# A change to a kernel

A Trainium2 kernel in Tile. Each change is traced through the code before it is run; then its result is given, and at the end why.

## The inputs

From the reference program:

~~~python
D_MODEL = 1024
BATCH = 1
SEQ = 1024
DEPTH = 1
CHUNK = 64
Q_BLOCK = 128
A_HEADS = 8
A_HEAD_DIM = 64
A_WIDTH = A_HEADS * A_HEAD_DIM
KV_LATENT = 128
IDX_HEADS = 8
IDX_DIM = 64
TOPK_MAX = 256
B_HEADS = 8
B_HEAD_DIM = 64
B_WIDTH = B_HEADS * B_HEAD_DIM
W_LORA = 64
A_LORA = 64
G_LORA = 128
D_FF = 4 * D_MODEL
RMS_EPS = 1e-6
GN_EPS = 64e-5
N_IN_A = A_WIDTH + KV_LATENT + IDX_HEADS * IDX_DIM + IDX_DIM + IDX_HEADS
N_IN_B = 3 * B_WIDTH + W_LORA + A_LORA + G_LORA
N_IN = N_IN_A + N_IN_B
MIX_WIDTH = A_WIDTH + B_WIDTH
kernel_name = 'hybrid_dsa_rwkv7_adaln_block'
_first_inputs = setup_inputs
~~~

The reference program's inputs, by name, type and shape:

~~~text
x: float32 [1, 1024, 1024]
c: float32 [1, 1024]
w_ada: float32 [1, 1024, 6144]
b_ada: float32 [1, 6144]
g_mix: float32 [1, 1024]
g_ffn: float32 [1, 1024]
w_in: float32 [1, 1024, 3016]
g_q: float32 [1, 64]
g_k: float32 [1, 64]
g_kv: float32 [1, 128]
w_uk: float32 [1, 128, 8, 64]
w_uv: float32 [1, 128, 8, 64]
mu_shift: float32 [1, 1792]
w0: float32 [1, 512]
w2: float32 [1, 64, 512]
a0: float32 [1, 512]
a2: float32 [1, 64, 512]
g2: float32 [1, 128, 512]
k_k: float32 [1, 512]
k_a: float32 [1, 512]
r_k: float32 [1, 8, 64]
ln_w: float32 [1, 512]
ln_b: float32 [1, 512]
w_out: float32 [1, 1024, 1024]
w_ff1: float32 [1, 1024, 4096]
w_ff2: float32 [1, 4096, 1024]
~~~

## The kernel

This version passes the check below. Parts that the changes do not touch are left out, as marked.

~~~python
import concourse.bass as bass
import concourse.tile as tile
from concourse import mybir
F32 = mybir.dt.float32
F32R = mybir.dt.float32r
BF16 = mybir.dt.bfloat16
I32 = mybir.dt.int32
AF = mybir.ActivationFunctionType
ALU = mybir.AluOpType
AX = mybir.AxisListType
PSUM = bass.MemoryType.PSUM
S = 1024
D = 1024
HALF = 512
FF = 4096
TOPK = 256
NEG = -1.0e30
EM05 = 0.6065306597126334
RMS_EPS = 1e-6
GN_EPS = 64e-5
LB = 1
SB = 2
UB = 4
OFF_B = 1224
C_Q, C_LAT, C_QI, C_KI = 0, 512, 640, 1152
PC = {}
_n = 0
for _name, _w in (("g_mix", 8), ("g_ffn", 8), ("b_ada", 48), ("c", 8), ("mu", 14), ("k_k", 4), ("k_a", 4),
                  ("r_k", 4), ("ln_w", 4), ("ln_b", 4), ("a0", 4), ("g_q", 1), ("g_k", 1), ("g_kv", 1)):
    PC[_name] = (_n, _w)
    _n += _w
NPC = _n
CC = {}
# ... lines 34 to 38 left out
NCC = _n
def make_consts():
    import numpy as np
    c = np.zeros((128, NCC), np.float32)
    def put(name, a):
        o, w = CC[name]
        c[:, o:o + w] = a
# ... lines 46 to 48 left out
    same = p[:, None] // 64 == p[None, :] // 64
# ... lines 50 to 70 left out
    put("cdiag", cd)
    return c
MARKS, MK = [], [None]
def body(tc, I, out, dbg=None):
    nc = tc.nc
    V, G, A, T = nc.vector, nc.gpsimd, nc.scalar, nc.tensor
    from contextlib import ExitStack
    ctx = ExitStack()
    def mmul(out, lhsT, rhs, start=True, stop=True, **kw):
        r = T.matmul(out, lhsT, rhs, start=start, stop=stop, **kw)
        if MK[0]:
            MARKS.append((MK[0], int(r.ins.name.split("-")[1])))
            MK[0] = None
        return r
    def mark(n):
        MK[0] = n
    cst = ctx.enter_context(tc.tile_pool(name="cst", bufs=1))
    per = ctx.enter_context(tc.tile_pool(name="per", bufs=1))
    wp = ctx.enter_context(tc.tile_pool(name="wp", bufs=2))
    hp = ctx.enter_context(tc.tile_pool(name="hp", bufs=1))
    dp_cm = tc.tile_pool(name="dp", bufs=1)
    dp = dp_cm.__enter__()
    pm = ctx.enter_context(tc.tile_pool(name="pm", bufs=1, space=PSUM))
    BANKS = dict(mm=2, dx=1, f=2, c=2, o=1)
    def pst(tag):
        return pm.tile([128, 512], F32, name="ps_" + tag, tag=tag, bufs=BANKS[tag])
    con = cst.tile([128, NCC], F32, name="con")
    prm = cst.tile([128, NPC], F32, name="prm")
    nc.sync.dma_start(prm, I["prm"])
    nc.sync.dma_start(con, I["con"])
    def C(name, a=0, b=None):
        o, w = CC[name]
        return con[:, o + a:o + (w if b is None else b)]
    def P(name, a=0, b=None):
        o, w = PC[name]
        return prm[:, o + a:o + (w if b is None else b)]
    ident = C("ident")
    ones128 = cst.tile([128, 128], F32, name="ones128")
    V.memset(ones128, 1.0)
    epsr = cst.tile([128, 1], F32, name="epsr")
    V.memset(epsr, RMS_EPS)
    epsg = cst.tile([128, 1], F32, name="epsg")
    V.memset(epsg, GN_EPS)
    dmat = cst.tile([128, 128], BF16, name="dmat")
    V.tensor_copy(dmat, C("dmat"))
    nsl = cst.tile([128, 8, 128], BF16, name="nsl")
    for h in range(8):
        G.tensor_scalar(nsl[:, h, :], ident, -2.0 * 2.0 ** -(h + 1), 1.0, ALU.mult, ALU.mult)
    omu = cst.tile([128, 14], F32, name="omu")
    V.tensor_scalar(omu, P("mu"), -1.0, 1.0, ALU.mult, ALU.add)
    oka = cst.tile([128, 4], F32, name="oka")
    V.tensor_scalar(oka, P("k_a"), -1.0, 1.0, ALU.mult, ALU.add)
    gqk = cst.tile([128, 1], F32, name="gqk")
    V.tensor_tensor(gqk, P("g_q"), P("g_k"), ALU.mult)
    V.tensor_scalar(gqk, gqk, 0.125, None, ALU.mult)
    w2a = cst.tile([65, 512], F32, name="w2a")
    nc.sync.dma_start(w2a[0:64], I["w2"])
    nc.sync.dma_start(w2a[64:65], I["w0"])
    a2w = cst.tile([128, 512], F32, name="a2w")
    nc.sync.dma_start(a2w[64:128], I["a2"])
    g2w = cst.tile([128, 512], F32, name="g2w")
    nc.sync.dma_start(g2w, I["g2"])
    mod = per.tile([128, 48], F32, name="mod")
    lastp = per.tile([128, 2, 14], F32, name="lastp")
    V.memset(lastp[:, 0, :], 0.0)
    Hst = [per.tile([128, 2, 64], F32, name=f"H{j}") for j in range(4)]
    for j in range(4):
        V.memset(Hst[j], 0.0)
    wn = [per.tile([128, 4, 8], F32, name=f"wn{i}") for i in range(2)]
# ... lines 140 to 142 left out
    rkvd = tc.dram_tile([12, 128, S], F32, name="rkvd")
    xwd = tc.dram_tile([128, S], F32, name="xwd")
    sgd = tc.dram_tile([128, S], F32, name="sgd")
    rnd = [tc.dram_tile([8, S], F32, name=f"rnd{i}") for i in range(3)]
    ssd = [tc.dram_tile([8, S], F32, name=f"ssd{i}") for i in range(3)]
    qid = tc.dram_tile([4, 128, S], F32, name="qid")
    kid = tc.dram_tile([64, S], F32, name="kid")
    vd = tc.dram_tile([S, 512], F32, name="vd")
    csil = cst.tile([128, 8, 32], F32, name="csil")
    V.memset(csil, 0.0)
    A.activation(csil[:, :, 0], P("c"), AF.Silu)
    g1 = per.tile([128, 16], F32, name="g1")
    def modulation(j, rp, bufs):
        mark('mod')
        pc = pst("dx")
        for nb in range(8):
            raw = rp.tile([128, 8, 128], F32, name="wraw", tag="wraw", bufs=bufs)
            col = j * 1024 + nb * 128
            nc.sync.dma_start(raw, I["w_ada"][:, col:col + 128].rearrange("(k p) n -> p k n", p=128))
            ps = pst("mm")
            for k in range(8):
                g = k % 4
                mmul(ps[32 * g:32 * g + 32, 0:128], csil[:, k, :], raw[:, k, :], start=(k < 4), stop=(k >= 4),
                     tile_position=(0, 32 * g))
            row = wp.tile([128, 128], F32, name="mrow", tag="mrow", bufs=2)
            A.copy(row, ps[:, 0:128])
            mmul(pc[:, nb:nb + 1], row, ones128[:, 0:1])
        V.tensor_tensor(mod[:, 8 * j:8 * j + 8], pc[:, 0:8], P("b_ada", 8 * j, 8 * j + 8), ALU.add)
    def mod_scale(n):
        sc = mod[:, 8:16] if n == 0 else mod[:, 32:40]
        gg = P("g_mix") if n == 0 else P("g_ffn")
        V.scalar_tensor_tensor(g1[:, 8 * n:8 * n + 8], sc, 1.0, gg, ALU.add, ALU.mult)
    def h_tiles(hp=hp):
        hh = hp.tile([128, 8, HALF], F32R, name="hh", tag="hh", bufs=1)
        hl = hp.tile([128, 8, HALF], F32R, name="hl", tag="hl", bufs=1)
        return hh, hl
    def norm_in(hf, xp, nb, tag):
        mark('norm%d' % hf)
        hh, hl = h_tiles()
        for tt in range(4):
            xin = xp.tile([128, D], F32, name="xin", tag="xin", bufs=nb)
            nc.sync.dma_start(xin, I["x"][hf * HALF + tt * 128:hf * HALF + tt * 128 + 128, :])
            jk = dp.tile([128, D], BF16, name="njk", tag="shy", bufs=2)
            ss = dp.tile([128, 2], F32, name="nss", tag="nss", bufs=2)
            A.activation(jk, xin, AF.Square, accum_out=ss[:, 0:1])
            A.activation(ss[:, 1:2], ss[:, 0:1], AF.Sqrt, scale=1.0 / D, bias=epsr)
            V.reciprocal(ss[:, 1:2], ss[:, 1:2])
            V.tensor_scalar(xin, xin, ss[:, 1:2], None, ALU.mult)
            for kk in range(2):
                ps = pst(tag)
                for k in range(4):
                    T.transpose(ps[:, k * 128:(k + 1) * 128], xin[:, (kk * 4 + k) * 128:(kk * 4 + k + 1) * 128], ident)
                v = xp.tile([128, 4, 128], F32, name="nv", tag="nv", bufs=nb)
                for k in range(4):
                    kx = kk * 4 + k
                    V.tensor_scalar(v[:, k, :], ps[:, k * 128:k * 128 + 128], g1[:, kx:kx + 1], mod[:, kx:kx + 1],
                                    ALU.mult, ALU.add)
                dst = (slice(None), slice(kk * 4, kk * 4 + 4), slice(tt * 128, tt * 128 + 128))
                A.copy(hh[dst], v)
                G.tensor_tensor(hl[dst], v, hh[dst].bitcast(F32), ALU.subtract)
        return hh, hl
    def load_xT(hf, xp):
        xT = xp.tile([128, 8, HALF], F32, name="xT", tag="xT", bufs=1)
        for tt in range(4):
            for kk in range(2):
                xin = xp.tile([128, HALF], F32, name="xin2", tag="s2", bufs=SB)
                row = hf * HALF + tt * 128
                nc.sync.dma_start(xin, I["x"][row:row + 128, kk * 512:kk * 512 + 512])
                ps = pst("dx")
                for k in range(4):
                    T.transpose(ps[:, k * 128:(k + 1) * 128], xin[:, k * 128:(k + 1) * 128], ident)
                A.copy(xT[:, kk * 4:kk * 4 + 4, tt * 128:tt * 128 + 128], ps.rearrange("p (k t) -> p k t", k=4))
        return xT
    def norm_T(xT, n, xp, hp):
        ps = pst("dx")
        for k in range(8):
            sq = xp.tile([128, HALF], F32, name="sq", tag="s2", bufs=SB)
            A.activation(sq, xT[:, k, :], AF.Square)
            g = k % 4
            mmul(ps[32 * g:32 * g + 32, :], ones128[:, 0:32], sq, start=(k < 4), stop=(k >= 4),
                 tile_position=(0, 32 * g))
        part = xp.tile([128, HALF], F32, name="part", tag="s2", bufs=SB)
        A.copy(part, ps)
        ps2 = pst("dx")
        mmul(ps2, C("sel"), part)
        rn = xp.tile([128, HALF], F32, name="rn", tag="rn", bufs=1)
        A.activation(rn, ps2, AF.Sqrt, scale=1.0 / D, bias=epsr)
        V.reciprocal(rn, rn)
        hh, hl = h_tiles(hp)
        for k in range(8):
            v = xp.tile([128, HALF], F32, name="hv", tag="s2", bufs=SB)
            V.tensor_tensor(v, xT[:, k, :], rn, ALU.mult)
            V.tensor_scalar(v, v, g1[:, 8 * n + k:8 * n + k + 1], mod[:, 24 * n + k:24 * n + k + 1], ALU.mult, ALU.add)
            A.copy(hh[:, k, :], v)
            V.tensor_tensor(hl[:, k, :], v, hh[:, k, :].bitcast(F32), ALU.subtract)
        return hh, hl
    def load_w(w, row0, nk, col0, M):
        raw = wp.tile([128, 8, 128], F32, name="wraw", tag="wraw", bufs=2)
        nc.sync.dma_start(raw[:, 0:nk, 0:M],
                          w[row0:row0 + nk * 128, col0:col0 + M].rearrange("(k p) n -> p k n", p=128))
        hi = wp.tile([128, 8, 128], F32R, name="whi", tag="whi", bufs=2)
        lo = wp.tile([128, 8, 128], F32R, name="wlo", tag="wlo", bufs=2)
        A.copy(hi[:, 0:nk, 0:M], raw[:, 0:nk, 0:M])
        G.tensor_tensor(lo[:, 0:nk, 0:M], raw[:, 0:nk, 0:M], hi[:, 0:nk, 0:M].bitcast(F32), ALU.subtract)
        return hi, lo
    def dense(w, row0, nk, col0, M, rh, rl):
        hi, lo = load_w(w, row0, nk, col0, M)
        ps = pst("mm")
        for k in range(nk):
            mmul(ps[0:M], hi[:, k, 0:M], rh(k), start=(k == 0), stop=False)
            mmul(ps[0:M], hi[:, k, 0:M], rl(k), start=False, stop=False)
            mmul(ps[0:M], lo[:, k, 0:M], rh(k), start=False, stop=(k == nk - 1))
        return ps
    def proj(hf, hT, col0, M):
        return dense(I["w_in"], 0, 8, col0, M, lambda k: hT[0][:, k, :], lambda k: hT[1][:, k, :])
    def shifted(hf, hT, mi, col0, dst=None):
        ps = proj(hf, hT, OFF_B + col0, 128)
        t1 = dp.tile([128, HALF], F32, name="sh1", tag="sh1", bufs=2)
        A.activation(t1, ps, AF.Identity, scale=omu[:, mi:mi + 1])
        y = dst if dst is not None else dp.tile([128, HALF], F32, name="shy", tag="shy", bufs=2)
        mu = P("mu", mi, mi + 1)
        V.scalar_tensor_tensor(y[:, 1:HALF], ps[:, 0:HALF - 1], mu, t1[:, 1:HALF], ALU.mult, ALU.add)
        V.scalar_tensor_tensor(y[:, 0:1], lastp[:, hf, mi:mi + 1], mu, t1[:, 0:1], ALU.mult, ALU.add)
        if hf == 0:
            A.copy(lastp[:, 1, mi:mi + 1], ps[:, HALF - 1:HALF])
        return y
    def stat(ps, src, j):
        mmul(ps[0:8, :], C("ind", 8 * j, 8 * j + 8), src, start=(j == 0), stop=(j == 3))
    def inverse(ps, i, sl, floor, scale, bias):
        st = dp.tile([8, HALF], F32, name="stt", tag="fsq", bufs=2)
        A.copy(st, ps[0:8, :])
        nc.sync.dma_start(ssd[i][:, sl], st)
        r = dp.tile([128, 32], F32, name="sti", tag="sti", bufs=2)
        nc.sync.dma_start(r, ssd[i][:, sl].rearrange("r (q n) -> r q n", n=32))
        A.activation(r, r, AF.Sqrt, scale=scale, bias=bias)
        if floor:
            V.tensor_scalar(r, r, floor, None, ALU.max)
        V.reciprocal(r, r)
        nc.sync.dma_start(rnd[i][:, sl].rearrange("r (q n) -> r q n", n=32), r)
    def spread(dst, i, j, sl):
        for h in range(2):
            nc.sync.dma_start(dst[h * 64:h * 64 + 64], rnd[i][2 * j + h:2 * j + h + 1, sl].to_broadcast([64, HALF]))
    def rwkv_proj(hf, hT):
        mark('bproj%d' % hf)
        sl = slice(hf * HALF, hf * HALF + HALF)
        pss = pst("dx")
        for i, nm in ((1, "k"), (0, "r"), (2, "v")):
            if i == 0:
                y = shifted(hf, hT, 0, 1536)
                A.activation(y[0:64], y[0:64], AF.Tanh)
                nc.sync.dma_start(xwd[:, sl], y)
                y = shifted(hf, hT, 1, 1664)
                A.activation(y, y, AF.Sigmoid)
                nc.sync.dma_start(sgd[:, sl], y)
            for j in range(4):
                y = shifted(hf, hT, 2 + i * 4 + j, i * 512 + j * 128)
                nc.sync.dma_start(rkvd[i * 4 + j, :, sl], y)
                if i == 1:
                    sq = dp.tile([128, HALF], F32, name="fsq", tag="fsq", bufs=2)
                    A.activation(sq, y, AF.Square, scale=P("k_k", j, j + 1))
                    stat(pss, sq, j)
            if i == 1:
                inverse(pss, 0, sl, 1e-12, 1.0, 0.0)
    def c3(x):
        return x.rearrange("p (c t) -> p c t", t=64)
    def flat(x):
        return x.rearrange("p a b -> p (a b)")
    def rwkv_feat(hf, j, L4, bd, gp, rp):
        mark('feat%d%d' % (hf, j))
        tw, xa, sg = L4
        sl = slice(hf * HALF, hf * HALF + HALF)
        def tmp(nm, tag=None, bufs=1):
            return rp.tile([128, HALF], F32, name=nm, tag=tag or nm, bufs=bufs)
        rT, kT = tmp("rT"), tmp("kT")
        v2 = rp.tile([128, 8, 2, 64], F32, name="v2", tag="v2", bufs=1)
# ... lines 318 to 321 left out
        KR, Lb = (gp.tile([128, 8, 2, 64], F32, name=n, tag=n, bufs=2) for n in ("KR", "Lb"))
        WC = gp.tile([128, 8], F32, name="WC", tag="WC", bufs=2)
        bvs = gp.tile([128, HALF], F32, name="bvs", tag="bvs", bufs=3)
        sig = rp.tile([128, 4, 128], F32, name="sig", tag="wincl", bufs=1)
        ps = pst("f")
# ... lines 327 to 336 left out
        A.activation(aT, pa, AF.Sigmoid, bias=P("a0", j, j + 1))
        kp = tmp("kp")
        A.activation(kp, aT, AF.Identity, scale=P("k_a", j, j + 1), bias=oka[:, j:j + 1])
# ... lines 340 to 351 left out
        A.activation(wi, pw, AF.Exp, scale=-EM05)
        A.activation(wr, pw, AF.Exp, scale=EM05)
# ... lines 354 to 362 left out
        BKs = rp.tile([128, 8, 2, 64], F32, name="BKs", tag="BKs", bufs=1)
        wcb = WC.unsqueeze(2).to_broadcast([128, 8, 64])
        G.tensor_tensor(BKs[:, :, 0, :], c3(Bh), wcb, ALU.mult)
        G.tensor_tensor(BKs[:, :, 1, :], c3(Kh), wcb, ALU.mult)
        return dict(KR=KR, Lb=Lb, WC=WC, bvs=bvs, Kh=Kh, BKs=BKs, v2=v2, **{n: t[j % len(t)] for n, t in bd.items()})
    def gram(src, KR, dst, tag):
        for u in (0, 4):
            pz = pst(tag)
            for c in range(4):
                cc = u + c
                for h in range(2):
                    r = slice(h * 64, h * 64 + 64)
                    mmul(pz[r, c * 128:c * 128 + 128], src[r, cc * 64:cc * 64 + 64], flat(KR[r, cc, :, :]),
                         tile_position=(h * 64, h * 64))
            V.tensor_tensor(dst[:, u:u + 4, :, :].rearrange("p a b c -> p a (b c)"),
                            pz.rearrange("p (a b) -> p a b", a=4),
                            C("zmask").unsqueeze(1).to_broadcast([128, 4, 128]), ALU.mult)
    def rwkv_feat2(hf, j, R, gp):
        R["Mt"] = Mt = gp.tile([128, 8, 2, 64], F32, name="Mt", tag="Mt", bufs=1)
        R["BKn"] = BKn = gp.tile([128, 8, 128], F32, name="BKn", tag="BKn", bufs=1)
        R["UV"] = UV = gp.tile([128, 8, 128], F32, name="UV", tag="UV", bufs=1)
        gram(R["Kh"], R["KR"], Mt, "c")
        for u in (0, 4):
# ... lines 386 to 388 left out
            pn3 = pn.rearrange("p (a b) -> p a b", a=4)
            A.copy(UV[64:128, u:u + 4, :], pn3[64:128])
            for h in range(2):
                r = slice(h * 64, h * 64 + 64)
                A.copy(R["Vbd"][r, u:u + 4, h, :], pn3[r, :, h * 64:h * 64 + 64])
        for u in (0, 4):
            pn = pst("c")
            for c in range(4):
                T.transpose(pn[:, c * 128:c * 128 + 128], flat(R["BKs"][:, u + c, :, :]), ident)
            A.copy(BKn[:, u:u + 4, :], pn.rearrange("p (a b) -> p a b", a=4))
    def rwkv_inv(hf, j, R, rp):
        mark('inv%d%d' % (hf, j))
        Lb, TT = R["Lb"], R["TT"]
        Ld = rp.tile([128, 8, 32], F32, name="Ld", tag="Ld", bufs=1)
        for qd in range(4):
            o = 32 * (qd % 2)
            r = slice(32 * qd, 32 * qd + 32)
            (A.copy if qd % 2 else V.tensor_copy)(Ld[r], Lb[r, :, 0, o:o + 32])
        Lu = rp.tile([128, 32, 32], F32, name="Lu", tag="Lu", bufs=1)
        V.transpose(Lu, Ld.rearrange("p u t -> p t u").unsqueeze(2).to_broadcast([128, 32, 4, 8]))
        Y = rp.tile([128, 32, 8], F32, name="Y", tag="Y", bufs=1)
        V.tensor_copy(Y.rearrange("p a b -> p (a b)"), C("yinit"))
        tmp = rp.tile([128, 128], F32, name="ytmp", tag="ytmp", bufs=1)
# ... lines 412 to 423 left out
        AT = rp.tile([128, 8, 32], F32, name="AT", tag="AT", bufs=1)
# ... lines 425 to 428 left out
        Gs = rp.tile([128, 8, 32], F32, name="Gs", tag="Gs", bufs=1)
        for u in range(8):
            for par in range(2):
                r0 = 64 * par
                mmul(pg[r0 + 32:r0 + 64, u * 32:u * 32 + 32], Lb[r0:r0 + 32, u, 0, 32:64], AT[r0:r0 + 32, u, :],
                     tile_position=(r0, r0 + 32))
        for par in range(2):
            r = slice(64 * par + 32, 64 * par + 64)
            A.copy(Gs[r].rearrange("p a b -> p (a b)"), pg[r, 0:256])
        pf = pst("c")
        for u in range(8):
            for par in range(2):
                r0 = 64 * par
                mmul(pf[r0:r0 + 32, u * 32:u * 32 + 32], Gs[r0 + 32:r0 + 64, u, :], TT[r0 + 32:r0 + 64, u, 32:64],
                     tile_position=(r0 + 32, r0))
        for par in range(2):
            r = slice(64 * par, 64 * par + 32)
            A.copy(TT[r, :, 32:64], pf[r, 0:256].rearrange("p (a b) -> p a b", b=32))
    def rwkv_chain(hf, j, R, rp):
        mark('chain%d%d' % (hf, j))
        KR, Lb, Mt, BKn, UV, Vbd, WC, TT = (R[n] for n in ("KR", "Lb", "Mt", "BKn", "UV", "Vbd", "WC", "TT"))
        H, Xb, Ub = Hst[j], R["Xb"], R["Ub"]
        On = rp.tile([128, 4, 2, 64], F32, name="On", tag="On", bufs=2)
        for c in range(8):
            px, pu, ph = pst("o"), pst("c"), pst("c")
            mmul(px[:, 0:128], flat(Mt[:, c, :, :]), flat(Vbd[:, c, :, :]), start=True, stop=False,
                 skip_group_check=True)
            mmul(px[:, 0:128], flat(KR[:, c, :, :]), flat(H), start=False, stop=False, skip_group_check=True)
            for h in range(2):
                V.tensor_copy(Xb[h * 64:h * 64 + 64, h, :], px[0:64, h * 64:h * 64 + 64])
            mmul(pu[0:64, 0:128], TT[:, c, :], flat(Xb))
            V.tensor_copy(UV[0:64, c, :], pu[0:64, 0:128])
            for h in range(2):
                A.copy(Ub[h * 64:h * 64 + 64, h, :], pu[0:64, h * 64:h * 64 + 64])
            mmul(ph[:, 0:128], BKn[:, c, :], UV[:, c, :])
            mmul(px[64:128, 0:128], Lb[:, c, 1, :], flat(Ub), start=False, stop=True, tile_position=(0, 64),
                 skip_group_check=True)
            for h in range(2):
                r = slice(h * 64, h * 64 + 64)
                V.scalar_tensor_tensor(H[r, h, :], H[r, h, :], WC[r, c:c + 1], ph[r, h * 64:h * 64 + 64],
                                       ALU.mult, ALU.add)
            p = (c % 2) * 64
            A.copy(On[p:p + 64, c // 2, :, :].rearrange("p b c -> p (b c)"), px[64:128, 0:128])
        return On
    def rwkv_out(hf, j, R, On, sg, rp):
        mark('rout%d%d' % (hf, j))
        O16 = On.rearrange("p a c d -> p (a c) d")
        st = rp.tile([128, 2, 8], F32, name="gst", tag="gst", bufs=2)
        V.tensor_reduce(st[:, 0, :], O16, AX.X, ALU.add)
        V.tensor_scalar(st[:, 0, :], st[:, 0, :], 1.0 / 64, None, ALU.mult)
        V.tensor_tensor(O16, O16, st[:, 0, :].unsqueeze(2).to_broadcast([128, 8, 64]), ALU.subtract)
        sq = rp.tile([128, 8, 64], F32, name="gsq", tag="gsq", bufs=1)
        A.activation(sq, O16, AF.Square)
        V.tensor_reduce(st[:, 1, :], sq, AX.X, ALU.add)
        A.activation(st[:, 1, :], st[:, 1, :], AF.Sqrt, scale=1.0 / 64, bias=epsg)
        V.reciprocal(st[:, 1, :], st[:, 1, :])
# ... lines 485 to 488 left out
        ob = rp.tile([128, HALF], F32, name="ob", tag="gsq", bufs=1)
        A.activation(ob, pn, AF.Identity, scale=P("ln_w", j, j + 1), bias=P("ln_b", j, j + 1))
# ... lines 491 to 495 left out
    def attn_proj(hf, hT):
# ... lines 497 to 499 left out
        def t2(nm, tag, bufs=2):
            return dp.tile([128, HALF], F32, name=nm, tag=tag, bufs=bufs)
        def stats(x, j, pss):
            s2 = t2("asq", "fsq")
            A.activation(s2, x, AF.Square)
            stat(pss, s2, j)
        def rescale(i, pss, gcol, dst):
            inverse(pss, i, sl, None, 1.0 / 64, epsr)
            for j in range(4):
                y = t2("ary", "shy")
                nc.sync.dma_start(y, dst(j))
                pb = t2("arb", "sh1")
                spread(pb, i, j, sl)
                if gcol is None:
                    V.tensor_tensor(y, y, pb, ALU.mult)
                else:
                    V.scalar_tensor_tensor(y, y, gcol, pb, ALU.mult, ALU.mult)
                nc.sync.dma_start(dst(j), y)
        ps = proj(hf, hT, C_KI, 72)
# ... lines 519 to 530 left out
        ps = proj(hf, hT, C_LAT, 128)
# ... lines 532 to 535 left out
        pc = pst("dx")
        mmul(pc, ones128, sq)
        rn = t2("arn", "arn", 1)
        A.activation(rn, pc, AF.Sqrt, scale=1.0 / 128, bias=epsr)
# ... lines 540 to 542 left out
        wkv = wp.tile([128, 2, 512], F32, name="wkv", tag="wraw", bufs=2)
# ... lines 544 to 546 left out
        for j in range(4):
            pk = pst("mm")
            mmul(pk, wkv[:, 0, j * 128:j * 128 + 128], cT)
            kr = t2("kr0", "shy")
            A.copy(kr, pk)
            stats(kr, j, pss)
            nc.sync.dma_start(khd[j, :, sl], kr)
        for tt in range(4):
            pv = pst("mm")
            mmul(pv, cT[:, tt * 128:tt * 128 + 128], wkv[:, 1, :])
            vs = t2("vs", "sh1")
            A.copy(vs, pv)
            nc.sync.dma_start(vd[t0 + tt * 128:t0 + tt * 128 + 128, :], vs)
        rescale(1, pss, None, lambda j: khd[j, :, sl])
        pss = pst("dx")
        for j in range(4):
            ps = proj(hf, hT, C_Q + j * 128, 128)
            qr = t2("qr0", "shy")
            A.copy(qr, ps)
            stats(qr, j, pss)
            nc.sync.dma_start(qhd[hf, j], qr)
        rescale(2, pss, gqk, lambda j: qhd[hf, j])
    def indexer(hf, ap, mp):
        mark('idx%d' % hf)
        def width(b):
            return (4 * hf + b + 1) * 128
        masks = []
        for b in range(4):
            mk = mp.tile([128, width(b)], BF16, name=f"mk{b}", tag=f"mk{b}", bufs=1)
            masks.append(mk)
        blocks = [b for b in range(4) if 4 * hf + b >= 2]
        for b in range(4):
            if b not in blocks:
                W = width(b)
                if W > 128:
                    V.memset(masks[b][:, 0:W - 128], 0.0)
                V.tensor_copy(masks[b][:, W - 128:W], C("cdiag"))
        nb = len(blocks)
        sc = {}
        SW = (hf + 1) * HALF
        kir = ap.tile([128, S], F32, name="kir", tag="kir", bufs=1)
        for r in (0, 64):
            nc.sync.dma_start(kir[r:r + 64, 0:SW], kid[:, 0:SW])
        kiH = ap.tile([128, S], F32R, name="kiH", tag="kiH", bufs=1)
        kiL = ap.tile([64, S], F32R, name="kiL", tag="kiL", bufs=1)
        A.copy(kiH[:, 0:SW], kir[:, 0:SW])
        V.tensor_tensor(kiL[:, 0:SW], kir[0:64, 0:SW], kiH[0:64, 0:SW].bitcast(F32), ALU.subtract)
        for b in blocks:
            s_ = ap.tile([128, width(b)], F32, name=f"sc{b}", tag=f"sc{b}", bufs=1)
            sc[b] = s_
        for h in range(8):
            qr = ap.tile([64, HALF], F32, name="iqr", tag="iqr", bufs=2)
            nc.sync.dma_start(qr, qid[h // 2, (h % 2) * 64:(h % 2) * 64 + 64, hf * HALF:hf * HALF + HALF])
            qs = ap.tile([128, HALF], F32R, name="iqs", tag="iqs", bufs=2)
            A.copy(qs[0:64], qr)
            V.tensor_tensor(qs[64:128], qr, qs[0:64].bitcast(F32), ALU.subtract)
            for b in blocks:
                W = width(b)
                s_ = sc[b]
                for c0 in range(0, W, 512):
                    n = min(512, W - c0)
                    ps = pst("f")
                    tq = slice(b * 128, b * 128 + 128)
                    mmul(ps[:, 0:n], qs[:, tq], kiH[:, c0:c0 + n], start=True, stop=False)
                    mmul(ps[:, 0:n], qs[0:64, tq], kiL[:, c0:c0 + n], start=False, stop=True)
                    rl = ap.tile([128, 512], F32, name="rl", tag="rl", bufs=3)
                    A.activation(rl[:, 0:n], ps[:, 0:n], AF.Relu)
                    if h == 0:
                        V.tensor_scalar(s_[:, c0:c0 + n], rl[:, 0:n], wn[hf][:, b, 0:1], None, ALU.mult)
                    else:
                        V.scalar_tensor_tensor(s_[:, c0:c0 + n], rl[:, 0:n], wn[hf][:, b, h:h + 1],
                                               s_[:, c0:c0 + n], ALU.mult, ALU.add)
        for b in blocks:
            V.memset(sc[b][0:64, width(b) - 64:width(b)], -3.0e38)
        vb = [b for i, b in enumerate(blocks) if i in (0, 3)]
        ab = [b for b in blocks if b not in vb]
        nv, na = len(vb), len(ab)
        jk = ap.tile([128, S], BF16, name="jk", tag="jk", bufs=1)
        jka = ap.tile([128, S], BF16, name="jka", tag="jka", bufs=1)
        def small(nm, n, dt=F32):
            return ap.tile([128, n], dt, name=nm, tag=nm, bufs=1)
        top = {}
        for b in vb:
            tp = ap.tile([128, width(b)], BF16, name=f"top{b}", tag=f"top{b}", bufs=1)
# ... lines 631 to 638 left out
        for bit in range(31, -1, -1):
# ... lines 640 to 645 left out
            for i, b in enumerate(vb):
                src = top[b] if bit >= 16 else sc[b]
                thr = 0.0 if bit == 31 else cand.bitcast(F32)[:, i:i + 1]
                V.tensor_scalar(jk[:, 0:width(b)], src, thr, 0.0, ALU.is_ge, ALU.add, accum_out=cv[:, i:i + 1])
            for i, b in enumerate(ab):
                if bit == 31:
# ... lines 652 to 664 left out
        for i, b in enumerate(ab):
            V.tensor_scalar(jk[:, 0:width(b)], sc[b], canda.bitcast(F32)[:, i:i + 1], 0.0, ALU.is_gt, ALU.add,
                            accum_out=ca[:, i:i + 1])
        up, lo16, cy = small("up", na), small("lo16", na, I32), small("cy", na)
        V.tensor_scalar(up, ca, TOPK - 0.5, None, ALU.is_ge)
        V.tensor_scalar(lo16, prea, 65535, None, ALU.bitwise_and)
        V.tensor_tensor(lo16, lo16, up, ALU.add)
        V.tensor_scalar(cy, lo16, 65535.5, None, ALU.is_ge)
        V.tensor_scalar(lo16, lo16, 65535, None, ALU.bitwise_and)
        V.tensor_scalar(prea, prea, 16, None, ALU.logical_shift_right)
        V.tensor_tensor(prea, prea, cy, ALU.add)
        V.tensor_scalar(prea, prea, 16, None, ALU.logical_shift_left)
        V.tensor_tensor(prea, prea, lo16, ALU.bitwise_or)
        V.tensor_tensor(canda, prea, xma, ALU.bitwise_xor)
        need = small("need", nb)
        zer = ap.tile([128, S], BF16, name="zer", tag="zer", bufs=1)
        V.memset(zer, 0.0)
        for i, b in enumerate(blocks):
            W = width(b)
# ... lines 684 to 686 left out
            gt = jk[:, 0:W]
            V.tensor_scalar(gt, sc[b], th, 0.0, ALU.is_gt, ALU.add, accum_out=need[:, i:i + 1])
            V.tensor_scalar(need[:, i:i + 1], need[:, i:i + 1], -1.0, float(TOPK), ALU.mult, ALU.add)
            eq = ap.tile([128, S], BF16, name="eq", tag="eq", bufs=1)
            V.tensor_scalar(eq[:, 0:W], sc[b], th, None, ALU.is_equal)
            V.tensor_tensor_scan(sc[b], eq[:, 0:W], zer[:, 0:W], 0.0, ALU.add, ALU.add)
            V.scalar_tensor_tensor(eq[:, 0:W], sc[b], need[:, i:i + 1], eq[:, 0:W], ALU.is_le, ALU.mult)
            V.tensor_tensor(gt, gt, eq[:, 0:W], ALU.add)
            V.tensor_scalar(masks[b], gt, -1.0, -NEG, ALU.add, ALU.mult)
        return masks
    def attention(hf, masks, ap):
        mark('attn%d' % hf)
        SW = (hf + 1) * HALF
        klo = [ap.tile([65, S], F32R, name=f"klo{h}", tag=f"klo{h}", bufs=1) for h in range(2)]
        qlo = [ap.tile([65, HALF], F32R, name=f"q2{h}", tag=f"q2{h}", bufs=1) for h in range(2)]
        for h in range(2):
            G.dma_start(klo[h][64:65, :], I["spos"])
        for j in range(4):
            vj = ap.tile([128, 8, 128], F32, name="vj", tag="vj", bufs=1)
# ... lines 706 to 708 left out
            for h in range(2):
                hr = slice(h * 64, h * 64 + 64)
                kr = ap.tile([128, S], F32, name="kr", tag="kr", bufs=1)
                nc.sync.dma_start(kr[0:64, 0:SW], khd[j, hr, 0:SW])
                nc.sync.dma_start(kr[64:128, 0:SW], khd[j, hr, 0:SW])
                k1 = ap.tile([128, S], F32R, name=f"kh{h}", tag=f"kh{h}", bufs=1)
                A.copy(k1[:, 0:SW], kr[:, 0:SW])
                V.tensor_tensor(klo[h][0:64, 0:SW], kr[0:64, 0:SW], k1[0:64, 0:SW].bitcast(F32), ALU.subtract)
                kh.append(k1)
                qr = ap.tile([64, HALF], F32, name="qr", tag="qr", bufs=2)
                nc.sync.dma_start(qr, qhd[hf, j, hr, :])
                q1 = ap.tile([128, HALF], F32R, name=f"qs{h}", tag=f"qs{h}", bufs=1)
                A.copy(q1[0:64], qr)
                V.tensor_tensor(q1[64:128], qr, q1[0:64].bitcast(F32), ALU.subtract)
                V.tensor_copy(qlo[h][0:64], q1[0:64].bitcast(F32))
                V.tensor_scalar(qlo[h][64:65], ones128[64:65, 0:1].to_broadcast([1, HALF]), 2.0 ** -(2 * j + h + 1),
                                None, ALU.mult)
                qs.append(q1)
            po = pst("o")
            for b in range(4):
                i = 4 * hf + b
                W = (i + 1) * 128
                tq = slice(b * 128, b * 128 + 128)
                PT = []
                for h in range(2):
                    hd = 2 * j + h
                    L = ap.tile([128, S], F32, name="L", tag="L", bufs=2)
                    m2 = ap.tile([128, 4], F32, name="m2", tag="m2", bufs=4)
                    npc = (W + 511) // 512
                    for pc in range(npc):
                        c0 = pc * 512
                        n = min(512, W - c0)
                        ps = pst("f")
                        last = pc == npc - 1
                        mmul(ps[:, 0:n], qs[h][:, tq], kh[h][:, c0:c0 + n], start=True, stop=False)
                        mmul(ps[:, 0:n], qlo[h][:, tq], klo[h][:, c0:c0 + n], start=False, stop=not last)
                        if last:
                            mmul(ps[:, n - 128:n], nsl[:, hd, :], dmat, start=False, stop=True)
                        V.tensor_tensor_reduce(L[:, c0:c0 + n], ps[:, 0:n], masks[b][:, c0:c0 + n], 1.0, -3e38,
                                               ALU.add, ALU.max, m2[:, pc:pc + 1])
                    if npc == 2:
                        V.tensor_scalar(m2[:, 2:3], m2[:, 0:1], m2[:, 1:2], -1.0, ALU.max, ALU.mult)
# ... lines 751 to 755 left out
                    pT = ap.tile([128, S], F32, name=f"PT{h}", tag=f"PT{h}", bufs=1)
                    for pc in range(npc):
                        c0 = pc * 512
                        n = min(512, W - c0)
                        px = pst("c")
                        for s in range(n // 128):
                            T.transpose(px[:, s * 128:s * 128 + 128], L[:, c0 + s * 128:c0 + s * 128 + 128], ident)
                        (A.copy if (pc + h) % 2 else V.tensor_copy)(pT[:, c0:c0 + n], px[:, 0:n])
                    PT.append(pT)
                for s in range(i + 1):
                    for h in range(2):
                        mmul(po[h * 64:h * 64 + 64, tq], vj[:, s, h * 64:h * 64 + 64], PT[h][:, s * 128:s * 128 + 128],
                             start=(s == 0), stop=(s == i), tile_position=(0, h * 64), skip_group_check=True)
            oa = ap.tile([128, HALF], F32, name="oa", tag="oa", bufs=2)
            A.copy(oa, po)
            nc.sync.dma_start(mixd[j, :, hf * HALF:hf * HALF + HALF], oa)
    def out_proj(hf, xp, hp):
        mark('oproj%d' % hf)
        xT = load_xT(hf, xp)
        mh = hp.tile([128, 8, HALF], F32R, name="hh", tag="hh", bufs=1)
        ml = hp.tile([128, 8, HALF], F32R, name="hl", tag="hl", bufs=1)
        for k in range(8):
            v = xp.tile([128, HALF], F32, name="hv", tag="s2", bufs=SB)
            nc.sync.dma_start(v, mixd[k, :, hf * HALF:hf * HALF + HALF])
            A.copy(mh[:, k, :], v)
            V.tensor_tensor(ml[:, k, :], v, mh[:, k, :].bitcast(F32), ALU.subtract)
        for d in range(8):
            ps = dense(I["w_out"], 0, 8, d * 128, 128, lambda k: mh[:, k, :], lambda k: ml[:, k, :])
            V.scalar_tensor_tensor(xT[:, d, :], ps, mod[:, 16 + d:17 + d], xT[:, d, :], ALU.mult, ALU.add)
        return xT
    def ffn(hf, xT, hT, fp, xp, hook=None):
        mark('ffn%d' % hf)
        GF = 4
        for fg in range(FF // 128 // GF):
            if hook and fg == 6:
                hook()
                mark('ffn%d' % hf)
            uh, ul = [], []
            for f in range(GF):
                ps = dense(I["w_ff1"], 0, 8, (fg * GF + f) * 128, 128,
                           lambda k: hT[0][:, k, :], lambda k: hT[1][:, k, :])
                r = fp.tile([128, HALF], F32, name="ur", tag="s2", bufs=SB)
                A.activation(r, ps, AF.Relu)
                a = fp.tile([128, HALF], F32R, name="uh", tag="uh", bufs=UB)
                b = fp.tile([128, HALF], F32R, name="ul", tag="ul", bufs=UB)
                A.activation(a, r, AF.Square)
                V.tensor_tensor(r, r, r, ALU.mult)
                V.tensor_tensor(b, r, a.bitcast(F32), ALU.subtract)
                uh.append(a)
                ul.append(b)
            for d in range(8):
                ps = dense(I["w_ff2"], fg * GF * 128, GF, d * 128, 128, lambda k: uh[k], lambda k: ul[k])
                V.scalar_tensor_tensor(xT[:, d, :], ps, mod[:, 40 + d:41 + d], xT[:, d, :], ALU.mult, ALU.add)
        for tt in range(4):
            for kk in range(2):
                o = xp.tile([128, HALF], F32, name="xout", tag="s2", bufs=SB)
                ps = pst("f" if hf else "dx")
                for k in range(4):
                    T.transpose(ps[:, k * 128:k * 128 + 128], xT[:, kk * 4 + k, tt * 128:tt * 128 + 128], ident)
                (A.copy if kk else V.tensor_copy)(o, ps)
                row = hf * HALF + tt * 128
                nc.sync.dma_start(out[0, row:row + 128, kk * 512:kk * 512 + 512], o)
    with tc.tile_pool(name="m0", bufs=1, reuse_waits="tile") as xp:
        modulation(1, xp, 12)
        modulation(0, xp, 12)
        mod_scale(0)
    with tc.tile_pool(name="nx", bufs=1, reuse_waits="tile") as xp:
        hT0 = norm_in(0, xp, 2, "f")
    dpc = [hT0, None]
    def rwkv(hf):
        with tc.tile_pool(name=f"rg{hf}", bufs=1, reuse_waits="tile") as gp:
            with tc.tile_pool(name=f"rf{hf}", bufs=1, reuse_waits="tile") as rp:
                sl = slice(hf * HALF, hf * HALF + HALF)
                tw = rp.tile([65, HALF], F32, name="tw", tag="tw")
                xa = rp.tile([128, HALF], F32, name="xa", tag="xa")
                sg = rp.tile([128, HALF], F32, name="sg", tag="sg")
                G.memset(tw[64:65], 1.0)
                nc.sync.dma_start(tw[0:64], xwd[0:64, sl])
                nc.sync.dma_start(xa[64:128], xwd[64:128, sl])
                nc.sync.dma_start(sg, sgd[:, sl])
                bd = dict(Vbd=[gp.tile([128, 8, 2, 64], F32, name="Vbd")],
                          TT=[gp.tile([128, 8, 64], F32, name=f"TT{i}") for i in range(2)],
                          Xb=[gp.tile([128, 2, 64], F32, name=f"Xb{i}") for i in range(2)],
                          Ub=[gp.tile([128, 2, 64], F32, name=f"Ub{i}") for i in range(2)])
                for ts in bd.values():
                    for t in ts:
                        G.memset(t, 0.0)
                L4 = (tw, xa, sg)
                R, On = {}, {}
                R[0] = rwkv_feat(hf, 0, L4, bd, gp, rp)
                rwkv_inv(hf, 0, R[0], rp)
                R[1] = rwkv_feat(hf, 1, L4, bd, gp, rp)
                for j in range(4):
                    rwkv_feat2(hf, j, R[j], gp)
                    On[j] = rwkv_chain(hf, j, R[j], rp)
                    if j > 0:
                        rwkv_out(hf, j - 1, R[j - 1], On[j - 1], sg, rp)
                    if j < 3:
                        rwkv_inv(hf, j + 1, R[j + 1], rp)
                    if j < 2:
                        R[j + 2] = rwkv_feat(hf, j + 2, L4, bd, gp, rp)
                rwkv_out(hf, 3, R[3], On[3], sg, rp)
    def attn(hf):
        with tc.tile_pool(name=f"mk{hf}", bufs=1, reuse_waits="tile") as mp:
            with tc.tile_pool(name=f"ix{hf}", bufs=1, reuse_waits="tile") as ap:
                masks = indexer(hf, ap, mp)
            with tc.tile_pool(name=f"at{hf}", bufs=1, reuse_waits="tile") as ap:
                attention(hf, masks, ap)
    rwkv_proj(0, hT0)
    rwkv(0)
    attn_proj(0, hT0)
    for j in range(2, 6):
        modulation(j, wp, 2)
    mod_scale(1)
    hT1 = norm_in(1, dp, 1, "dx")
    attn(0)
    rwkv_proj(1, hT1)
    attn_proj(1, hT1)
    dp_cm.__exit__(None, None, None)
    with tc.tile_pool(name="ff0", bufs=1, reuse_waits="tile") as fp:
        rwkv(1)
        attn(1)
        with tc.tile_pool(name="ff1", bufs=1, reuse_waits="tile") as fq:
            st = []
            def second():
                xT = out_proj(1, fq, fq)
                st.extend([xT, norm_T(xT, 1, fq, fq)])
            xT = out_proj(0, fp, hp)
            ffn(0, xT, norm_T(xT, 1, fp, hp), fp, fp, second)
            ffn(1, st[0], st[1], fp, fq)
    ctx.close()
def _layout(inp):
    import numpy as np
    def cols(a):
        a = np.asarray(a, np.float32).reshape(-1)
        return a.reshape(-1, 128).T
    mu = np.asarray(inp["mu_shift"]).reshape(-1)
    order = np.concatenate([mu[1536:1664], mu[1664:1792], mu[0:1536]])
    parts = dict(g_mix=cols(inp["g_mix"]), g_ffn=cols(inp["g_ffn"]), b_ada=cols(inp["b_ada"]), c=cols(inp["c"]),
                 mu=cols(order), k_k=cols(inp["k_k"]), k_a=cols(inp["k_a"]), r_k=cols(inp["r_k"]),
                 ln_w=cols(inp["ln_w"]), ln_b=cols(inp["ln_b"]), a0=cols(inp["a0"]),
                 g_q=np.tile(np.asarray(inp["g_q"]).reshape(-1, 1), (2, 1)),
                 g_k=np.tile(np.asarray(inp["g_k"]).reshape(-1, 1), (2, 1)),
                 g_kv=np.asarray(inp["g_kv"]).reshape(-1, 1))
    prm = np.zeros((128, NPC), np.float32)
    for n, a in parts.items():
        o, w = PC[n]
        prm[:, o:o + w] = a
    arr = dict(x=np.asarray(inp["x"])[0], w_ada=np.asarray(inp["w_ada"])[0], w_in=np.asarray(inp["w_in"])[0],
               w_out=np.asarray(inp["w_out"])[0], w_ff1=np.asarray(inp["w_ff1"])[0],
               w_ff2=np.asarray(inp["w_ff2"])[0], w2=np.asarray(inp["w2"])[0], w0=np.asarray(inp["w0"]).reshape(1, 512),
               a2=np.asarray(inp["a2"])[0], g2=np.asarray(inp["g2"])[0],
               w_uk=np.asarray(inp["w_uk"])[0].reshape(128, 512), w_uv=np.asarray(inp["w_uv"])[0].reshape(128, 512),
               prm=prm, con=make_consts(), spos=np.arange(S, dtype=np.float32).reshape(1, S))
    return {k: np.ascontiguousarray(v) for k, v in arr.items()}
def kernel(**inputs):
    import concourse.bacc as _bacc
    import concourse.tile as _tile
    from concourse.bass_utils import run_bass_kernel_spmd as _run
    nc = _bacc.Bacc("TRN2", target_bir_lowering=False, num_devices=1)
    arr = _layout(inputs)
    arrays, I = {}, {}
    for n, a in arr.items():
        arrays[f"in_{n}_dram"] = a
        I[n] = nc.dram_tensor(f"in_{n}_dram", a.shape, mybir.dt.from_np(a.dtype), kind="ExternalInput").ap()
    out = nc.dram_tensor("out_0_dram", (1, S, D), F32, kind="ExternalOutput").ap()
    with _tile.TileContext(nc) as tc:
        body(tc, I, out)
    r = _run(nc, [arrays], core_ids=[0])
    return r.results[0]["out_0_dram"]
~~~

## The check

Each version is built for the chip and then run in the instruction-level simulator with its race detector on. The run must end, and the outputs must be finite and agree with the reference within bounds. A version can fail by a data race, a semaphore race, a deadlock, NaN or inf, wrong values, a read of memory that it has not written, or a refusal by the build. The simulator fills memory that was never written with NaN and refuses most reads of bytes that still belong to an earlier tile. Tile gives a tile its slot at its first write; tiles of one tag take their slots in the order in which the code first writes them, while other ready work may be reordered; a deadlock over slots is found when the kernel is built.

## Change 1, to the kernel above

~~~diff
--- before.py
+++ after.py
@@ -152,22 +152,23 @@
     V.memset(csil, 0.0)
     A.activation(csil[:, :, 0], P("c"), AF.Silu)
     g1 = per.tile([128, 16], F32, name="g1")
-    def modulation(j, rp, bufs):
+    def modulation(j, nb, pool, bufs, tag):
         mark('mod')
-        pc = pst("dx")
-        for nb in range(8):
-            raw = rp.tile([128, 8, 128], F32, name="wraw", tag="wraw", bufs=bufs)
-            col = j * 1024 + nb * 128
-            nc.sync.dma_start(raw, I["w_ada"][:, col:col + 128].rearrange("(k p) n -> p k n", p=128))
-            ps = pst("mm")
-            for k in range(8):
-                g = k % 4
-                mmul(ps[32 * g:32 * g + 32, 0:128], csil[:, k, :], raw[:, k, :], start=(k < 4), stop=(k >= 4),
-                     tile_position=(0, 32 * g))
-            row = wp.tile([128, 128], F32, name="mrow", tag="mrow", bufs=2)
-            A.copy(row, ps[:, 0:128])
-            mmul(pc[:, nb:nb + 1], row, ones128[:, 0:1])
-        V.tensor_tensor(mod[:, 8 * j:8 * j + 8], pc[:, 0:8], P("b_ada", 8 * j, 8 * j + 8), ALU.add)
+        raw = pool.tile([128, 8, 128], F32, name="wraw", tag="wraw", bufs=bufs)
+        col = j * 1024 + nb * 128
+        nc.sync.dma_start(raw, I["w_ada"][:, col:col + 128].rearrange("(k p) n -> p k n", p=128))
+        ps = pst(tag)
+        for k in range(8):
+            g = k % 4
+            mmul(ps[32 * g:32 * g + 32, 0:128], csil[:, k, :], raw[:, k, :], start=(k < 4), stop=(k >= 4),
+                 tile_position=(0, 32 * g))
+        row = wp.tile([128, 128], F32, name="mrow", tag="mrow", bufs=2)
+        A.copy(row, ps[:, 0:128])
+        mmul(ps[:, 128:129], row, ones128[:, 0:1])
+        m = 8 * j + nb
+        V.tensor_tensor(mod[:, m:m + 1], ps[:, 128:129], P("b_ada", m, m + 1), ALU.add)
+    fill = [False]
+    later = [(j, nb) for j in range(2, 6) for nb in range(8)]
     def mod_scale(n):
         sc = mod[:, 8:16] if n == 0 else mod[:, 32:40]
         gg = P("g_mix") if n == 0 else P("g_ffn")
@@ -254,6 +255,8 @@
             mmul(ps[0:M], lo[:, k, 0:M], rh(k), start=False, stop=(k == nk - 1))
         return ps
     def proj(hf, hT, col0, M):
+        if later and fill[0]:
+            modulation(*later.pop(0), wp, 2, "dx")
         return dense(I["w_in"], 0, 8, col0, M, lambda k: hT[0][:, k, :], lambda k: hT[1][:, k, :])
     def shifted(hf, hT, mi, col0, dst=None):
         ps = proj(hf, hT, OFF_B + col0, 128)
@@ -769,26 +772,27 @@
             oa = ap.tile([128, HALF], F32, name="oa", tag="oa", bufs=2)
             A.copy(oa, po)
             nc.sync.dma_start(mixd[j, :, hf * HALF:hf * HALF + HALF], oa)
-    def out_proj(hf, xp, hp):
+    def load_mixed(hf, xp, hp):
         mark('oproj%d' % hf)
         xT = load_xT(hf, xp)
-        mh = hp.tile([128, 8, HALF], F32R, name="hh", tag="hh", bufs=1)
-        ml = hp.tile([128, 8, HALF], F32R, name="hl", tag="hl", bufs=1)
+        mh, ml = h_tiles(hp)
         for k in range(8):
             v = xp.tile([128, HALF], F32, name="hv", tag="s2", bufs=SB)
             nc.sync.dma_start(v, mixd[k, :, hf * HALF:hf * HALF + HALF])
             A.copy(mh[:, k, :], v)
             V.tensor_tensor(ml[:, k, :], v, mh[:, k, :].bitcast(F32), ALU.subtract)
+        return xT, mh, ml
+    def out_proj(hf, xT, mh, ml):
+        mark('oproj%d' % hf)
         for d in range(8):
             ps = dense(I["w_out"], 0, 8, d * 128, 128, lambda k: mh[:, k, :], lambda k: ml[:, k, :])
             V.scalar_tensor_tensor(xT[:, d, :], ps, mod[:, 16 + d:17 + d], xT[:, d, :], ALU.mult, ALU.add)
-        return xT
-    def ffn(hf, xT, hT, fp, xp, hook=None):
+    def ffn(hf, xT, hT, fp, xp, hooks={}):
         mark('ffn%d' % hf)
         GF = 4
         for fg in range(FF // 128 // GF):
-            if hook and fg == 6:
-                hook()
+            if fg in hooks:
+                hooks[fg]()
                 mark('ffn%d' % hf)
             uh, ul = [], []
             for f in range(GF):
@@ -816,8 +820,9 @@
                 row = hf * HALF + tt * 128
                 nc.sync.dma_start(out[0, row:row + 128, kk * 512:kk * 512 + 512], o)
     with tc.tile_pool(name="m0", bufs=1, reuse_waits="tile") as xp:
-        modulation(1, xp, 12)
-        modulation(0, xp, 12)
+        for j in (1, 0):
+            for nb in range(8):
+                modulation(j, nb, xp, 12, "mm")
         mod_scale(0)
     with tc.tile_pool(name="nx", bufs=1, reuse_waits="tile") as xp:
         hT0 = norm_in(0, xp, 2, "f")
@@ -863,26 +868,30 @@
                 attention(hf, masks, ap)
     rwkv_proj(0, hT0)
     rwkv(0)
+    fill[0] = True
     attn_proj(0, hT0)
-    for j in range(2, 6):
-        modulation(j, wp, 2)
-    mod_scale(1)
     hT1 = norm_in(1, dp, 1, "dx")
     attn(0)
     rwkv_proj(1, hT1)
     attn_proj(1, hT1)
+    assert not later
+    mod_scale(1)
     dp_cm.__exit__(None, None, None)
     with tc.tile_pool(name="ff0", bufs=1, reuse_waits="tile") as fp:
         rwkv(1)
         attn(1)
         with tc.tile_pool(name="ff1", bufs=1, reuse_waits="tile") as fq:
             st = []
-            def second():
-                xT = out_proj(1, fq, fq)
-                st.extend([xT, norm_T(xT, 1, fq, fq)])
-            xT = out_proj(0, fp, hp)
-            ffn(0, xT, norm_T(xT, 1, fp, hp), fp, fp, second)
-            ffn(1, st[0], st[1], fp, fq)
+            def load1():
+                st.append(load_mixed(1, fq, fq))
+            def proj1():
+                out_proj(1, *st[0])
+            def norm1():
+                st.append(norm_T(st[0][0], 1, fq, fq))
+            L0 = load_mixed(0, fp, hp)
+            out_proj(0, *L0)
+            ffn(0, L0[0], norm_T(L0[0], 1, fp, hp), fp, fp, {4: load1, 6: proj1, 7: norm1})
+            ffn(1, st[0][0], st[1], fp, fq)
     ctx.close()
 def _layout(inp):
     import numpy as np
~~~

### Trace

1. The diff, hunk by hunk.
 - `modulation(j, nb, pool, bufs, tag)` now handles one 128-column block per call. The `pc` bank is gone: one bank `ps = pst(tag)` takes the product in columns 0 to 127 and the transposed column in 128. `mod` is written one column at a time, and `fill` and `later` (32 pairs) are new.
 - `proj` issues `modulation(*later.pop(0), wp, 2, "dx")` before its `dense`. This touches the PSUM tag `dx` (1 bank), `wraw` (2 slots of `wp`) and `mrow` (2 slots).
 - `out_proj` is split into `load_mixed` and `out_proj`; `mh, ml` come from `h_tiles(hp)`.
 - `ffn` takes a dict of hooks.
 - The start-up runs 16 `modulation` calls on `mm`.
 - `fill[0] = True` is set after `rwkv(0)`, the block of later modulations is removed, `mod_scale(1)` moves after `attn_proj(1)`, and the hooks are at 4, 6 and 7.

2. The one-bank product. For k=0..3, `start=(k < 4)` opens quadrants 0..3 at columns 0 to 127; k=4..7 add with `start=False`. `A.copy(row, ps[:, 0:128])` then reads, and `mmul(ps[:, 128:129], row, ones128[:, 0:1])` writes column 128 with start. Could the second start spoil the first result? The Trainium skill's PSUM page says that a first matmul clears written bits over the bank, not data, and no later matmul adds to columns 0 to 127. `row` also depends on the copy, so the write to the bank comes after that read. M is 128 and N is 1, within one bank. `row` transposed against ones sums the four quadrant groups of 32 rows, as `pc` did before. The arithmetic is intact.

3. Indices of `mod`. `m = 8 * j + nb`: the first start-up call is j=1, nb=0, m=8; the last is j=0, nb=7, m=7. The later ones run from 16 to 47. `mod_scale(0)` reads 8:16 and `norm_in` reads 0:8, both written at start-up. `csil`, `prm` and `ones128` exist before. At start-up the tag is `mm` with 2 banks and nothing held across calls, so those 16 calls flow.

4. How many filled calls? `rwkv_proj(1)` calls `shifted` 2 + 12 = 14 times. `attn_proj` shows projections for `C_KI`, `C_LAT` and four at `C_Q`; lines 519 to 530 are left out, so whether the C_QI ones go through `proj` cannot be read. Printed calls alone give 6 + 14 + 6 = 26; with four more in each half, 34. The `assert not later` therefore rests on unprinted lines and is not counted as a fault.

5. Who else holds `dx` while `proj` runs? In `attn_proj`: `pss = pst("dx")`, then `for j in range(4): ps = proj(hf, hT, C_Q + j * 128, 128)` ... `stats(qr, j, pss)`, then `rescale(2, pss, ...)`, whose `inverse` reads it by `A.copy(st, ps[0:8, :])`. So `pss` is live from the stat of j=0 until the copy after the stat of j=3. `BANKS` gives `dx=1`. Does a filled modulation fall inside that span? With hf=0, `later` still holds at least 20 entries there, since the previous pops cannot exceed the few projections before it.
 - j=0: `modulation` a gets its slot at its first write, before `pss` has been written. It finishes and frees `dx`. Then dense runs, and stat 0 writes `pss`, which takes the only bank.
 - j=1: modulation b. Its raw DMA takes one `wraw` slot. Its matmul needs `dx`, held by `pss`, so it waits. Could other work pass it? The dense of j=1 does not read b's result. Its `load_w` raw takes the other `wraw` slot, is copied and subtracted, and is released. Stat 1 may run if the matmuls are reordered.
 - j=2: modulation c. Its raw is first written before that of the dense of j=2, in code order under tag `wraw`, and takes the freed second slot. Its matmul also waits for `dx`.
 - Still j=2: `load_w` needs a `wraw` slot. Slot one holds b's raw and slot two c's raw, and each is read only by matmuls that wait for `dx`.

6. Does anything free the circle? `dx` is released after `inverse` copies `pss`, which needs stats 2 and 3, which need the dense of j=2, which needs a `wraw` slot, which needs b's matmuls, which need `dx`. The bank cannot go to b before `pss`, since `pss` is first written at stat 0 and b afterwards, and tiles of one tag are first written in code order. The `raw` of c cannot be put after that of the dense for the same reason. Reordering the rest of the ready work changes nothing here: the cycle is closed on every schedule.

7. The same shape in `rwkv_proj(1)`: `pss = pst("dx")` is first written at `stat(pss, sq, 0)`, and the `shifted` calls for k blocks j=1, 2, 3 each issue a `dx` modulation before `inverse` copies `pss`. It would block likewise, but comes later. The start-up and `rwkv_proj(0)` escape because `fill[0]` is still False.

8. The remaining hunks. `mod_scale(1)` needs `mod[:, 32:40]` and feeds `g1[:, 8:16]`, read only in `norm_T`, called later. `load_mixed(1, fq, fq)` at fg=4 reads `mixd` after `attn(1)`. `st[0]` is the triple that `proj1` unpacks; `norm1` appends at `st[1]`, which `ffn(1, st[0][0], st[1], fp, fq)` reads. `norm_T`'s `hh`/`hl` follow the last matmul that reads `mh`/`ml`, with one slot each, so they can be granted after `proj1`. No name is read before it is bound. Space hardly changes.

9. Weighing: the arithmetic, indices and hooks hold. The circle between the single `dx` bank and the two `wraw` slots in the `C_Q` loop of `attn_proj(0)` is certain and is met while the kernel is being scheduled. The forecast is a deadlock over slots reported by the build.

Verdict before the run: it deadlocks (chance of passing: 4 in 100).

### Result

The version deadlocked.

~~~text
DeadlockException: Deadlock detected!
Tile xin_3365 (needed by I-3366, InstDMACopy from kernel.py::185) is waiting for a slot of tag 'xin' (without tag= or offset=, a tile's tag is its name) of pool 'dp' (bufs=1); all of that tag's slots are held by xin_3333.
Tile wraw_3206 (needed by I-3207, InstDMACopy from kernel.py::242) is waiting for a slot of tag 'wraw' (without tag= or offset=, a tile's tag is its name) of pool 'wp' (bufs=2); all of that tag's slots are held by wraw_3139, wraw_3191.
Tile ps_dx_3141 (needed by I-3142, InstMatmult from kernel.py::80) is waiting for a slot of tag 'dx' of pool 'pm' (bufs=1); all of that tag's slots are held by ps_dx_3086.
Tile Y_6528 (needed by I-6529, InstTensorCopy from kernel.py::413) is waiting for a slot of tag 'Y' (without tag= or offset=, a tile's tag is its name) of pool 'rf1' (bufs=1); all of that tag's slots are held by Y_6155.
Tile vj_4120 (needed by I-4121, InstDMACopy from kernel.py::709) is waiting for a slot of tag 'vj' (without tag= or offset=, a tile's tag is its name) of pool 'at0' (bufs=1); all of that tag's slots are held by vj_3936.
Tile kr_4135 (needed by I-4136, InstDMACopy from kernel.py::715) is waiting for a slot of tag 'kr' (without tag= or offset=, a tile's tag is its name) of pool 'at0' (bufs=1); all of that tag's slots are held by kr_4122.
Tile kh0_4125 (needed by I-4126, InstTensorCopy from kernel.py::718) is waiting for a slot of tag 'kh0' (without tag= or offset=, a tile's tag is its name) of pool 'at0' (bufs=1); all of that tag's slots are held by kh0_3941.
If the tiles on a line above must be live at the same time, raise bufs= for their tag or give some of them another tag.
  line 931, in kernel: with _tile.TileContext(nc) as tc:
~~~

## Trying a fix

Steps 5 and 6 found it. `ps_dx_3086` is `pss`; `wraw_3139` and `wraw_3191` are the raws of modulations b and c; `ps_dx_3141` is b's bank; `wraw_3206` is the dense raw of j=2. The fill needs a bank that no `pss` holds, in `rwkv_proj(1)` too.

~~~diff
--- before.py
+++ after.py
@@ -257,5 +257,5 @@
     def proj(hf, hT, col0, M):
         if later and fill[0]:
-            modulation(*later.pop(0), wp, 2, "dx")
+            modulation(*later.pop(0), wp, 2, "mm")
         return dense(I["w_in"], 0, 8, col0, M, lambda k: hT[0][:, k, :], lambda k: hT[1][:, k, :])
     def shifted(hf, hT, mi, col0, dst=None):
~~~

A filled block now takes one of two `mm` banks and returns it after its own add, so its `wraw` slot no longer waits for `pss`. The same edit covers `rwkv_proj(1)`. Bank and SBUF totals stay the same. The error was raised after `body`, so `assert not later` held. What remains is a projection result held over left-out lines, or a fault in the hooks that the deadlock hid; both look unlikely. Chance of passing: 88 in 100.

The patched version passed the check.

The passing run confirms that the cycle is gone and that no second fault was behind it for this check; no run tested a hunk alone, and the patched version was not run on a chip. The patch cures the fault: filled blocks no longer ask for the bank that `pss` holds, in `rwkv_proj(1)` and `attn_proj(1)` too. It adds no order constraint beyond sharing the two `mm` banks with `dense` and with `pk` and `pv` in `attn_proj`, and keeps the fill.

## Why change 1 failed

The rule that decides the case, slots per tag granted in code order, is stated under "The check"; `BANKS` gives `dx` a single slot. Before the change, every call of `modulation`, each of which took `pc = pst("dx")`, stood outside the `pss` spans: two at start-up and four after `attn_proj(0, hT0)`. No helper called inside a span then asked for `dx`.

On a chip. The build stops while the instructions are being ordered, so no program exists and nothing reaches a chip.

The trace in hindsight. Steps 5 and 6 decided it. Step 4 rightly left the count of `proj` calls open. The failing run already shows that there were enough of them, since its message names a tile of pool `rf1`, which `rwkv(1)` creates after `assert not later`, so the assert held; the patched version confirms it. Step 7's second span was not run on its own; in the patched version its circle is gone, since fills use `mm`. One reason in step 7 is false: the start-up does not escape because `fill[0]` is False, since it calls `modulation` directly; it escapes because it passes `"mm"` and holds no `pss`, as step 3 says. This does not touch the verdict.

To carry over. When work is inserted into a shared helper, list the tiles its callers hold open across the call, and check that the inserted work does not wait for a tag whose slots are all held by those tiles while it holds slots the caller needs to finish.
